# A change to a kernel

A Trainium2 kernel in raw Bass. Each change is traced through the code before it is run; then its result is given, and at the end why.

## The inputs

From the reference program:

~~~python
D_MODEL = 1024
BATCH = 1
SEQ = 256
DEPTH = 2
D_MIX = D_MODEL
CONV_CH = D_MIX // 2
SGU_CH = D_MIX - CONV_CH
CONV_GROUPS = 8
SGU_HEADS = 4
SGU_HEAD_DIM = SGU_CH // SGU_HEADS
CONV_WIDTH = 31
CHUNK = 128
D_IN = 2 * CONV_CH + 2 * SGU_CH
D_FF = 2816
N_EXPERTS = 8
TOP_K = 2
N_DENSE = (DEPTH + 1) // 2
N_MOE = DEPTH // 2
EPS = 1e-6
DEPTH_2 = 1
N_META = 16
BLOCK = 128
PAD = BLOCK - N_META
HEAD_DIM = 64
SB_HEADS = 8
SB_WIDTH = SB_HEADS * HEAD_DIM
SWA_Q_HEADS = 16
SWA_KV_HEADS = 2
SWA_GROUP = SWA_Q_HEADS // SWA_KV_HEADS
SWA_WIDTH = SWA_Q_HEADS * HEAD_DIM
SWA_KV_WIDTH = SWA_KV_HEADS * HEAD_DIM
WINDOW = 128
ROPE_THETA = 10000.0
RMS_EPS = 1e-6
SPLITS = (SB_WIDTH, SB_WIDTH, SB_WIDTH, SWA_WIDTH, SWA_KV_WIDTH, SWA_KV_WIDTH, SB_WIDTH, SWA_WIDTH, D_MODEL, D_MODEL)
IN_COLS = sum(SPLITS)
_drawn_inputs = setup_inputs
def setup_inputs(seed=0):
    out = dict(first_inputs(seed))
    for name, value in second_inputs(seed + 1).items():
        if name != "x":
            out[name + "_2"] = value
    return out
def setup_inputs(seed=0):
    import zlib
    import numpy as np
    out = dict(_drawn_inputs(seed))
    spreads = {}
    factors = {'conv_nb': 3.478,
     'sgu_nb': 3.863,
     'norm_gain_2': 7.977,
     'attn_sinks_2': 8.0,
     'final_norm_gain_2': 2.707}
    for name, (base, spread) in spreads.items():
        noise = np.random.default_rng([zlib.crc32(name.encode()), seed]).standard_normal(out[name].shape)
        drawn = base * np.exp(spread * noise) if base else spread * noise
        out[name] = __import__('jax').numpy.asarray(drawn.astype(out[name].dtype))
    for name, factor in factors.items():
        out[name] = (out[name] * factor).astype(out[name].dtype)
    return out
~~~

## The kernel

This version passes the check below. Parts that the changes do not touch are left out, as marked.

~~~python
import numpy as np
import concourse.bass as bass
from concourse import mybir
F32 = mybir.dt.float32
F32R = mybir.dt.float32r
BF16 = mybir.dt.bfloat16
I32 = mybir.dt.int32
ALU = mybir.AluOpType
ACT = mybir.ActivationFunctionType
AX = mybir.AxisListType
P = 128
T = 256
NB = T // P
D = 1024
KT = D // P
# ... lines 16 to 22 left out
NE = 8
EPS = 1e-6
# ... lines 25 to 30 stand in the diff
GW = 704
TW = 352
LAYER_CHUNKS = MIX_CHUNKS + FFN_CHUNKS
MOE0 = LAYER_CHUNKS + MIX_CHUNKS
SLOTB = 2560
BCH_IN, BCH_SB, BCH_SW, BCH_OUT = 20, 2, 4, 4
Q2W = 320
META = 16
HD = 64
SBH, SWH, KVH = 8, 16, 2
SBW = SBH * HD
SWW = SWH * HD
KVW = KVH * HD
O_SBQ, O_SBK, O_SBV, O_SWQ = 0, 512, 1024, 1536
O_SWK, O_SWV, O_SBZ, O_SWZ = 2560, 2688, 2816, 3328
O_GSB, O_GSW = 4352, 5376
IN2 = 6400
QKV = O_SBZ
def constants():
# ... lines 50 to 63 left out
    before = (i[:, None] < i[None, :]).astype(float)
# ... lines 65 to 67 left out
    upto = -(i[:, None] >= i[None, :]).astype(float)
# ... lines 69 to 71 left out
    meta = np.full((P, P), NEG)
# ... lines 73 to 85 left out
def model_program(nc, a, out):
# ... lines 87 to 90 left out
    def place(name, shape, dt, cursor=None):
        cur = at if cursor is None else cursor
        t = nc.alloc_sbuf_tensor_at(name, list(shape), dt, offset=cur[0])
        cur[0] += nbytes(shape, dt)
        return t
    ring_at = at[0]
    raw = place("raw", [P, RAWS, SLOT], F32)
    high = place("high", [P, SPLITS, SLOT], F32R)
# ... lines 99 to 105 stand in the diff
    x = place("x", [P, NB, D], F32)
    xT_hi = place("xT_hi", [P, KT, T], F32R)
    xT_lo = place("xT_lo", [P, KT, T], F32R)
    gain = place("gain", [P, D], F32)
# ... lines 110 to 120 left out
    R0 = at[0]
    assert R0 + 56320 <= nc.sbuf_usable_end, (R0, nc.sbuf_usable_end)
    xn = nc.alloc_sbuf_tensor_at("xn", [P, NB, D], F32, offset=R0)
    cur = [R0 + 8192]
# ... lines 125 to 150 left out
    cur = [R0]
# ... lines 152 to 155 left out
    cur = [R0]
# ... lines 157 to 166 left out
    cur = [nc.sbuf_usable_end // 32 * 32 - 2112]
    croute = place("croute", [P, 2 * P + NE * NE + NE], F32, cur)
    before, ones = croute[:, 0:P], croute[:, P:2 * P]
# ... lines 170 to 175 left out
    cur = [R0 + 22528]
# ... lines 177 to 188 left out
    which = place("which", [P, 3, NE], F32, cur)
    planf = place("planf", [P, 4], F32, cur)
    dots = place("dots", [P, 3, 5, NE], F32, cur)
    assert cur[0] <= R0 + 22528 + 11264, cur
    meta_kv = place("meta_kv", [P, 1280], F32, spare)
# ... lines 194 to 204 stand in the diff
    sbkTm = place("sbkTm", [P, SBH // 2, 2, META], F32, cur)
    swkk = place("swkk", [P, NB, 2 * KVW], F32, cur)
    swkT = place("swkT", [P, KVH, T], F32, cur)
    swkTm = place("swkTm", [P, KVH, META], F32, cur)
# ... lines 209 to 217 left out
    work = cur[0]
    rtmp = place("rtmp", [P, (SWH + KVH) * HD], F32, [work])
    cur = [work]
    sb_a = place("sb_a", [P, 2, 3 * P], F32, cur)
    sb_m_ = place("sb_m", [P, 2, 3 * P], F32, cur)
# ... lines 223 to 227 left out
    sb_am = place("sb_am", [META, 2 * T], F32, left)
    sb_mm = place("sb_mm", [META, 2 * T], F32, left)
    sb_wm = place("sb_wm", [META, 2 * T], F32, left)
    assert left[0] <= ring_end, (left, ring_end)
# ... lines 232 to 240 stand in the diff
    merged = qkv[:, :, O_SBK:O_SBK + D]
    ps = nc.alloc_psum_tensor("ps", [P, 8, 512], F32)
    TP = (4, 5)
    DOWN = (6, 7, 0, 1)
    def f(t):
        return t.bitcast(F32)
    def sem(name):
# ... lines 248 to 254 stand in the diff
    region_free = sem("region_free")
    small_landed, gain_b_landed = sem("small_landed"), sem("gain_b_landed")
# ... lines 257 to 323 left out
    def slot_view(ring, s, rows, width, kt=None):
        return ring[:, s, 0:rows * width].rearrange("p (t n) -> p t n", t=rows)
    def load(sp, c, src):
        if c >= RAWS:
            sp.wait_ge(lo_made, c - RAWS + 1)
        rows, width = src.shape[1], src.shape[2]
        sp.dma_start(slot_view(raw, c % RAWS, rows, width), src).then_inc(w_landed[c % RAWS], 16)
    def load_item(sp, i, j, src):
        sp.wait_ge(lo_made, chunk(i, j - RAWS + 1))
        rows, width = src.shape[1], src.shape[2]
        sp.dma_start(slot_view(raw, j % RAWS, rows, width), src).then_inc(w_landed[j % RAWS], 16)
    def make_high(act, c):
        act.wait_ge(w_landed[c % RAWS], 16 * (c // RAWS + 1))
        if c >= SPLITS:
            act.wait_ge(w_used, c - SPLITS + 1)
        n = words(c)
        nc.scalar.activation(high[:, c % SPLITS, 0:n], raw[:, c % RAWS, 0:n], ACT.Copy).then_inc(hi_made, 1)
    def make_high_item(act, i, j):
        act.wait_ge(w_landed[j % RAWS], 16 * (MOE0 // RAWS + j // RAWS + 1) + i * (16 * FFN_CHUNKS // RAWS))
        act.wait_ge(w_used, chunk(i, j - SPLITS + 1))
        n = words(chunk(0, j))
        nc.scalar.activation(high[:, j % SPLITS, 0:n], raw[:, j % RAWS, 0:n], ACT.Copy).then_inc(hi_made, 1)
# ... lines 346 to 356 left out
        for _ in range(count):
            nc.tensor.transpose(ps[:, bank, 0:P], ident, ident)
    def three(out, xh, xl, wh, wl, first, last):
        nc.tensor.matmul(out, xh, wh, start=first, stop=False)
        nc.tensor.matmul(out, xh, wl, start=False, stop=False)
        return nc.tensor.matmul(out, xl, wh, start=False, stop=last)
    def row_product(hT, lT, tiles, s, acc_of, blocks, first, last, rings=None, done=None):
        hr, lr = rings or (high, low)
        wh, wl = (slot_view(r, s, len(tiles), D) for r in (hr, lr))
# ... lines 366 to 382 left out
    BATCHES = ((0, 4), (4, 8), (8, 11), (11, 15), (15, 19), (19, 22))
# ... lines 384 to 389 left out
        return next(n for n, (lo, hi) in enumerate(BATCHES) if lo <= tile < hi)
    NORMS = 7
    xm_landed, meta_sum, meta_std, meta_made = sem("xm_landed"), sem("meta_sum"), sem("meta_std"), sem("meta_made")
    mt_zero, mt_filled, mt_hi_made, mt_lo_made = sem("mt_zero"), sem("mt_filled"), sem("mt_hi_made"), sem("mt_lo_made")
    masks_made = sem("masks_made")
    bz_read, meta_read = sem("bz_read"), sem("meta_read")
    rope_made, qk_filled, qk_made = sem("rope_made"), sem("qk_filled"), sem("qk_made")
    sbz_filled, sb_log_made, sb_m_made, sbs_filled, sb_w_made, sbo_filled, sbo_made = (
        sem("sbz_filled"), sem("sb_log_made"), sem("sb_m_made"), sem("sbs_filled"), sem("sb_w_made"),
        sem("sbo_filled"), sem("sbo_made"))
    sc_filled, max_made, prob_made, sink_made, den_made = (
# ... lines 401 to 407 stand in the diff
    ANG = 2 * P + P + 4 * P
    def angle(n, which):
        return csec[:, ANG + 2 * HD * n + HD * which:ANG + 2 * HD * n + HD * which + HD]
    def words_b(c):
        return KT * Q2W if c < BCH_IN else 2 * D
# ... lines 413 to 425 stand in the diff
        return 2 + 2 * b + half
    def second_loads(sp, n_items):
        sp.wait_ge(w_used, chunk(n_items, 0) - 4)
        sp.dma_start(xm[:, :], a["meta_tokens_2"]).then_inc(xm_landed, 16)
# ... lines 430 to 437 stand in the diff
                n = c - BCH_IN
# ... lines 439 to 445 stand in the diff
        sp.wait_ge(out_written, 32)
    def second_small_loads(pool):
# ... lines 448 to 450 left out
        pool.memset(sbkTm[:, :, :, :], 0.0).then_inc(mt_zero, 1)
# ... lines 452 to 457 left out
    def second_scalar(act, n_items, prepare, norm_std, xt_high):
        steps = [0]
        def step(ins):
            steps[0] += 1
            ins.then_inc(act_steps, 1)
            act.wait_ge(act_steps, steps[0])
        made = [0]
# ... lines 465 to 475 stand in the diff
        norm_std(4, 0)
        norm_std(4, 1)
        act.wait_ge(xm_landed, 16)
        nc.scalar.activation(xm_junk[:, :], xm[:, :], ACT.Square, accum_out=meta_s[:, 0:1]).then_inc(meta_sum, 1)
        act.wait_ge(meta_sum, 1)
        nc.scalar.activation(meta_s[:, 1:2], meta_s[:, 0:1], ACT.Sqrt, bias=eps[0:META, 0:1], scale=1.0 / D).then_inc(meta_std, 1)
# ... lines 482 to 487 left out
        nc.scalar.activation(mT_hi[:, :, 0:META], ps[:, 2, 0:KT * META].rearrange("p (t n) -> p t n", t=KT),
                             ACT.Copy).then_inc(mt_hi_made, 1)
        xt_high(4, 0)
        xt_high(4, 1)
        for q in range(9):
            high_upto(q + 2)
            act.wait_ge(bw_used, q + 1)
            w = min(Q2W, QKV - q * Q2W)
# ... lines 496 to 504 stand in the diff
            pair = bank.rearrange("p (t n) -> p t n", t=2)
            if n < 2:
                nc.scalar.activation(sbqT[:, 2 * n:2 * n + 2, :], pair, ACT.Copy, scale=HD ** -0.5).then_inc(qk_made, 1)
            elif n < 4:
                nc.scalar.activation(sbkT[:, 2 * n - 4:2 * n - 2, :], pair, ACT.Copy).then_inc(qk_made, 1)
            elif n == 4:
# ... lines 511 to 513 left out
                nc.scalar.activation(swkTm[:, :, :], bank[:, 4 * META:6 * META].rearrange("p (t n) -> p t n", t=2),
                                     ACT.Copy).then_inc(qk_made, 1)
            elif n == 5:
                nc.scalar.activation(swkT[:, :, :], pair, ACT.Copy).then_inc(qk_made, 1)
# ... lines 518 to 545 stand in the diff
            if w:
                act.wait_ge(pt_filled, 4 * w)
            for n in range(8):
                ins = nc.scalar.activation(prob[:, n, :], ps[:, sw_place(n)[0], sw_place(n)[1]:sw_place(n)[1] + T], ACT.Exp,
                                           bias=nmax[:, n:n + 1], accum_out=den[:, n:n + 1])
                ins.then_inc(prob_made, 1)
# ... lines 552 to 582 stand in the diff
                                         ACT.Copy).then_inc(ot_hi, 1)
        xt_high(5, 0)
        xt_high(5, 1)
        high_upto(23)
# ... lines 587 to 595 left out
    def second_vector(dve, n_items, step, norm_sum, norm_apply, xt_low):
        made = [0]
        def low_upto(c):
            while made[0] <= min(c, 29):
# ... lines 600 to 606 stand in the diff
        norm_sum(4)
        norm_apply(4, x, 0)
# ... lines 609 to 612 left out
        nc.vector.scalar_tensor_tensor(xm[:, :], xm[:, :], meta_s[:, 2:3], gain_b[0:META, :], ALU.mult, ALU.mult).then_inc(meta_made, 1)
# ... lines 614 to 619 left out
        nc.vector.tensor_tensor(mT_lo[:, :, 0:META], ps[:, 2, 0:KT * META].rearrange("p (t n) -> p t n", t=KT),
                                f(mT_hi[:, :, 0:META]), ALU.subtract).then_inc(mt_lo_made, 1)
        xt_low(4, 0)
        xt_low(4, 1)
        for q in range(9):
            low_upto(q + 2)
            if q in META_TILES:
                lo, hi, to = META_TILES[q]
# ... lines 628 to 634 stand in the diff
            s = src.rearrange("p (h d) -> p h d", h=heads)
            tmp = rtmp[0:rows, 0:heads * HD].rearrange("p (h d) -> p h d", h=heads)
# ... lines 637 to 643 left out
        step(nc.vector.tensor_copy(swkm[:, :].rearrange("p (g u d) -> p g u d", g=KVH, u=2),
                                   meta_kv[0:META, 1024:1152].rearrange("p (g o d) -> p g o d", g=KVH, o=1)
                                   .to_broadcast([META, KVH, 2, HD])))
        for b in range(NB):
            rotate(P, qkv[:, b, O_SWQ:O_SWV], SWH + KVH, b)
# ... lines 649 to 667 stand in the diff
            step(nc.vector.tensor_reduce(mx[:, :].rearrange("p (q r) -> p r q", r=2),
                                         ps[:, 0:4, :].rearrange("p (r a) (u n) -> p r (a u) n", r=2, u=2), AX.X, ALU.max))
            step(nc.vector.tensor_tensor(mx[:, :], mx[:, :], sinks[:, 8 * g:8 * g + 8], ALU.max))
            if w:
                dve.wait_ge(den_made, w)
            nc.vector.tensor_scalar(nmax[:, :], mx[:, :], -1.0, None, ALU.mult).then_inc(max_made, 1)
# ... lines 674 to 677 left out
            for fl in (1, 3):
                k = 4 * w + fl
                dve.wait_ge(pt_filled, k + 1)
                if k >= 2:
                    dve.wait_ge(pv_done, k - 1)
# ... lines 683 to 710 stand in the diff
                                            f(sbT_hi[:, 2 * m:2 * m + 2, :]), ALU.subtract).then_inc(ot_lo, 1)
        xt_low(5, 0)
        xt_low(5, 1)
        low_upto(23)
        for b in range(NB):
# ... lines 716 to 729 stand in the diff
        xt_low(6, 0)
        xt_low(6, 1)
        low_upto(29)
        def add_last(b):
            for half_ in range(2):
                part = x[:, b, half_ * 512:half_ * 512 + 512]
                if b == 0:
                    dve.wait_ge(acc_ready, 4)
                else:
                    dve.wait_ge(bw_used, BCH_IN + BCH_SB + BCH_SW + BCH_OUT)
                nc.vector.tensor_tensor(part, part, ps[:, DOWN[2 * b + half_], :], ALU.add).then_inc(x2_made, 1)
        add_last(0)
        norm_apply(6, xn, 0)
        add_last(1)
# ... lines 744 to 750 stand in the diff
        for k in range(KT):
            mm = nc.tensor.transpose(ps[:, 2, k * META:k * META + META], xm[:, k * P:k * P + P], ident[0:META, 0:META])
        mm.then_inc(mt_filled, 1)
        keep_warm(3, 16)
        norm_transposes(5, 4, 0)
# ... lines 756 to 789 stand in the diff
            if n >= 2:
                pe.wait_ge(qk_made, n - 1)
            bank = TP[n % 2]
# ... lines 793 to 798 left out
            else:
                for t in range(2):
                    for b in range(NB):
                        if n < 4:
                            first = (O_SBQ if n < 2 else O_SBK) + (2 * (n % 2) + t) * P
                            src = qkv[:, b, first:first + P]
                        elif n == 5:
                            src = swkk[:, b, t * P:t * P + P]
                        else:
                            first = O_SWQ + (2 * (n - 6) + t) * P
                            src = qkv[:, b, first:first + P]
                        mm = nc.tensor.transpose(ps[:, bank, (2 * t + b) * P:(2 * t + b + 1) * P], src, ident)
            mm.then_inc(qk_filled, 1)
        pe.wait_ge(qk_made, 10)
# ... lines 813 to 841 stand in the diff
            pe.wait_ge(sb_w_made, 2 * p + 2)
            for r in range(2):
                c = HD * (2 * p + r)
                v0, v1 = (qkv[:, b, O_SBV + c:O_SBV + c + HD] for b in range(NB))
                vm = meta_kv[0:META, 512 + c:512 + c + HD]
                o0, o1 = (ps[:, 6 + b, c:c + HD] for b in range(NB))
                nc.tensor.matmul(o0, sb_w[:, r, 0:P], v0, start=True, stop=False)
                nc.tensor.matmul(o0, sb_wm[:, r * T:r * T + P], vm, start=False, stop=True)
                nc.tensor.matmul(o1, sb_w[:, r, P:T], v0, start=True, stop=False)
                nc.tensor.matmul(o1, sb_w[:, r, T:3 * P], v1, start=False, stop=False)
# ... lines 852 to 863 stand in the diff
                pe.wait_ge(prob_made, 8 * w)
            else:
                pe.wait_ge(sb_w_made, 8)
            for n in range(8):
                bank, c = sw_place(n)
# ... lines 869 to 879 left out
        def pt_fill(w, fl):
# ... lines 881 to 885 left out
            pe.wait_ge(prob_made, 8 * w + 2 * fl + 2)
# ... lines 887 to 891 left out
        def sw_output(w, fl):
            b, g = w // 2, w % 2
# ... lines 894 to 907 stand in the diff
                else:
                    nc.tensor.matmul(o, pt[:, k % 2, 2 * n * P:2 * n * P + P], qkv[:, 0, vc:vc + HD], start=True, stop=False)
# ... lines 910 to 936 stand in the diff
        def branch(c, tiles, hT, lT, acc, first, last):
            pe.wait_ge(blo_made, c + 1)
            out_last = c == BCH_IN + BCH_SB + BCH_SW + BCH_OUT - 1
            mm = row_product(hT, lT, tiles, c % SPLITS, acc, NB, first, last, (highb, lowb), acc_ready if out_last else None)
# ... lines 941 to 948 stand in the diff
            branch(BCH_IN + BCH_SB + n, (2 * n, 2 * n + 1), xT_hi, xT_lo, merge_bank, n == 0, n == BCH_SW - 1)
        pe.wait_ge(merged_made, 8)
        big_transposes(lambda b, k: merged[:, b, k * P:k * P + P])
# ... lines 952 to 974 left out
    with nc.Block() as block:
        @block.sync
        def _(sp):
            for b in range(NB):
                sp.dma_start(x[:, b, :], a["x"][0, b * P:b * P + P, :]).then_inc(x_landed[b], 16)
            sp.dma_start(gain[:, :], a["norm_mix"][0:1, :].to_broadcast([P, D])).then_inc(gain_landed[0], 16)
            sp.dma_start(small[:, :], a["c_small"]).then_inc(small_landed, 16)
# ... lines 982 to 996 left out
            sp.wait_ge(routed, 1)
# ... lines 998 to 1005 left out
        def _(pool):
            def load_gain(n, src):
                pool.wait_ge(xn_made, 2 * n)
                pool.dma_start(gain[:, :], src.to_broadcast([P, D])).then_inc(gain_landed[1], 16)
# ... lines 1010 to 1019 left out
            def diagonals(l):
                pool.wait_ge(prep_made, 2 * l + 2)
                for k in range(TAPS):
# ... lines 1023 to 1025 left out
                    ins = pool.tensor_scalar(diag[:, k, :], ident, w, None, ALU.mult)
                ins.then_inc(diag_made, 1)
            def sgu_gain(l):
                for b in range(NB):
                    pool.wait_ge(vnorm_made, NB * SH * l + SH * (b + 1))
                    pool.tensor_tensor(v[:, b, :], v[:, b, :], sgu_g[:, :], ALU.mult).then_inc(vg_made, 1)
                    pool.wait_ge(vg_made, NB * l + b + 1)
                    pool.tensor_tensor(v[:, b, :], v[:, b, :], sgu_o[:, :], ALU.add).then_inc(vn_made, 1)
# ... lines 1034 to 1052 left out
        def _(act):
            made = [0]
            tables = [0]
            def high_upto(c):
                while made[0] <= c:
                    make_high(act, made[0])
                    made[0] += 1
# ... lines 1060 to 1077 left out
            def mixer(l):
# ... lines 1079 to 1096 left out
                for n in range(NB * SH):
                    act.wait_ge(vnorm_ready, l + 1)
                    b, hh = n // SH, n % SH
                    part = v[:, b, hh * P:hh * P + P]
# ... lines 1101 to 1122 left out
                for m in range(2):
                    act.wait_ge(yn_made, 2 * l + m + 1)
                    for t in (2 * m, 2 * m + 1):
                        ins = nc.scalar.activation(sq[:, t, :], yT[:, t, :], ACT.Silu, scale=cols[:, 8 + t:9 + t],
# ... lines 1127 to 1178 left out
            def item(i, mh, finish):
# ... lines 1180 to 1186 left out
                for j in range(3, FFN_CHUNKS + 2):
# ... lines 1188 to 1198 left out
                    if c in AFTER_T:
                        n = AFTER_T[c]
                        lo, hi = BATCHES[n]
# ... lines 1202 to 1228 left out
        def _(dve):
            made = [0]
            steps = [0]
            def low_upto(c):
                while made[0] <= c:
                    make_low(dve, made[0])
                    made[0] += 1
            def step(ins):
                steps[0] += 1
                ins.then_inc(dve_steps, 1)
                dve.wait_ge(dve_steps, steps[0])
# ... lines 1240 to 1258 left out
            def add_output(n, b):
                for half in range(2):
                    part = x[:, b, half * 512:half * 512 + 512]
# ... lines 1262 to 1276 left out
            def mixer(l):
# ... lines 1278 to 1294 left out
                def conv(first_tap, last_tap):
                    for k in range(first_tap, last_tap):
                        for n, t in enumerate(DVE_TILES, base + len(DVE_TILES) * k):
                            w = cols[:, 16 + TAPS * t + k:17 + TAPS * t + k]
                            src = cT[:, t, k:k + T]
                            if k == 0:
                                dve.wait_ge(ct_made, 2 * l + t // 2 + 1)
                                ins = nc.vector.tensor_scalar(yT[:, t, :], src, w, cols[:, 4 + t:5 + t], ALU.mult, ALU.add)
                            else:
                                dve.wait_ge(conv_step, n - len(DVE_TILES) + 1)
                                ins = nc.vector.scalar_tensor_tensor(yT[:, t, :], src, w, yT[:, t, :], ALU.mult, ALU.add)
# ... lines 1306 to 1324 left out
                for b in range(NB):
                    dve.wait_ge(sp_filled, 2 * l + b + 1)
                    dve.wait_ge(u_made, 2 * l + b + 1)
                    for hh in range(SH):
                        part = u[:, b, hh * P:hh * P + P]
# ... lines 1330 to 1784 left out
~~~

## The check

Each version is built for the chip and then run in the instruction-level simulator with its race detector on. The run must end, and the outputs must be finite and agree with the reference within bounds. A version can fail by a data race, a semaphore race, a deadlock, NaN or inf, wrong values, a read of memory that it has not written, or a refusal by the build. The simulator fills memory that was never written with NaN and refuses most reads of bytes that still belong to an earlier tile. The race detector takes semaphore waits and drains, with what follows from them, as order. Queue order serves between TensorE's matmuls and transposes, except in the row-tile case below; on another engine it does not order a compute instruction's write after an earlier compute instruction's read, whatever the distance. It also counts as data races, when nothing orders them, two engines on one PSUM bank and 32-partition quadrant, reads included; two matmuls from different row tiles of one tiling mode into one bank and quadrant; and two Pool instructions in which different Q7 cores both read or both write the same 16 partitions, the cores being counted from each operand's start partition. A wait on an engine's compute instruction covers its earlier compute instructions. Most reads of SBUF or PSUM bytes last written under another tensor's name are refused, padding included.

## Change 1, to the kernel above

~~~diff
--- before.py
+++ after.py
@@ -25,6 +25,7 @@
 ITEMS = NE + (2 * T) // (P + 1)
 NEG = -1e30
 RAWS, SPLITS = 4, 3
+RAWSB = 3
 SLOT = 3072
 MIX_CHUNKS = 12
 FFN_CHUNKS = 24
@@ -99,7 +100,7 @@
     low = place("low", [P, SPLITS, SLOT], F32R)
     ring_end = at[0]
     curb = [ring_at]
-    rawb = place("rawb", [P, RAWS, SLOTB], F32, curb)
+    rawb = place("rawb", [P, RAWSB, SLOTB], F32, curb)
     highb = place("highb", [P, SPLITS, SLOTB], F32R, curb)
     lowb = place("lowb", [P, SPLITS, SLOTB], F32R, curb)
     spare = curb
@@ -194,11 +195,12 @@
     mT_hi = place("mT_hi", [P, KT, P], F32R, spare)
     mT_lo = place("mT_lo", [P, KT, P], F32R, spare)
     swqT_at = [spare[0] - 8192]
+    z_sw = place("z_sw", [P, NB, SWW], F32, spare)
     assert spare[0] <= ring_end, (spare, ring_end)
     swqT = place("swqT", [P, SWH // 2, T], F32, swqT_at)
     cur = [R0]
     qkv = place("qkv", [P, NB, QKV], F32, cur)
-    sbz = place("sbz", [P, NB, Q2W], F32, cur)
+    z_sb = place("z_sb", [P, NB, SBW], F32, cur)
     gates_at = cur[0]
     sbqT = place("sbqT", [P, SBH // 2, T], F32, cur)
     sbkT = place("sbkT", [P, SBH // 2, T], F32, cur)
@@ -232,9 +234,9 @@
     pt = place("pt", [P, 2, 4 * P], F32, [spare[0]])
     xm = place("xm", [META, D], F32, [R0 + 22528])
     gain_b = place("gain_b", [P, D], F32, [R0 + 22528 + 4096])
-    xm_junk = place("xm_junk", [META, D], F32, [R0 + 33792])
+    xm_junk = place("xm_junk", [META, D], F32, [work])
     cur = [gates_at]
-    gsig = place("gsig", [P, NB, 2 * D], F32, cur)
+    gsig = place("gsig", [P, 2, NB, D], F32, cur)
     sbT_hi = place("sbT_hi", [P, SBW // P, T], F32R, cur)
     sbT_lo = place("sbT_lo", [P, SBW // P, T], F32R, cur)
     assert cur[0] <= nc.sbuf_usable_end
@@ -248,7 +250,7 @@
         return nc.alloc_semaphore(name)
     w_landed = [sem(f"w_landed{s}") for s in range(RAWS)]
     hi_made, lo_made, w_used = sem("hi_made"), sem("lo_made"), sem("w_used")
-    wb_landed = [sem(f"wb_landed{s}") for s in range(RAWS)]
+    wb_landed = [sem(f"wb_landed{s}") for s in range(RAWSB)]
     bhi_made, blo_made, bw_used = sem("bhi_made"), sem("blo_made"), sem("bw_used")
     x_landed = [sem(f"x_landed{b}") for b in range(NB)]
     gain_landed = [sem("gain0_landed"), sem("gain_landed")]
@@ -401,7 +403,7 @@
         sem("sc_filled"), sem("max_made"), sem("prob_made"), sem("sink_made"), sem("den_made"))
     pt_filled, pt_act, pt_dve, pv_done, swo_made = (
         sem("pt_filled"), sem("pt_act"), sem("pt_dve"), sem("pv_done"), sem("swo_made"))
-    zs_made, zmul_made, gs_made = sem("zs_made"), sem("zmul_made"), sem("gs_made")
+    block_ready, swz_made = sem("block_ready"), sem("swz_made")
     ot_filled, ot_hi, ot_lo = sem("ot_filled"), sem("ot_hi"), sem("ot_lo")
     merged_made, x2_made, out_written = sem("merged_made"), sem("x2_made"), sem("out_written")
     upto, minus_ones = csec[:, 0:P], csec[:, P:2 * P]
@@ -413,13 +415,18 @@
     META_TILES = {1: (192, 320, 0), 2: (0, 320, 128), 3: (0, 320, 448), 4: (0, 256, 768), 8: (0, 256, 1024)}
     META_ORDER = sorted(META_TILES)
     SBO, SWO = O_SBQ, O_SWQ
-    def gates_of(q):
+    def gate_pieces(q):
         out = []
-        for kind, start, width, to in (("z", O_SBZ, SBW, SBO), ("z", O_SWZ, SWW, SWO), ("g", O_GSB, 2 * D, 0)):
+        for func, start, width, target in ((ACT.Silu, O_SBZ, SBW, lambda b: z_sb[:, b, :]), (ACT.Silu, O_SWZ, SWW, lambda b: z_sw[:, b, :]),
+                                           (ACT.Sigmoid, O_GSB, D, lambda b: gsig[:, 0, b, :]),
+                                           (ACT.Sigmoid, O_GSB + D, D, lambda b: gsig[:, 1, b, :])):
             lo, hi = max(start, q * Q2W), min(start + width, (q + 1) * Q2W)
             if lo < hi:
-                out.append((kind, lo - q * Q2W, hi - q * Q2W, to + lo - start))
+                out.append((func, lo - q * Q2W, hi - q * Q2W, [target(b)[:, lo - start:hi - start] for b in range(NB)]))
         return out
+    SW_FIRST = 13
+    SB_BANKS = (2, 2, 0, 2)
+    SB_META = (4, 4, 5, 4)
     def sw_place(n):
         return 2 * (n % 2) + n // 4, (n // 2 % 2) * T
     def merge_bank(b, half):
@@ -430,8 +437,8 @@
         sp.dma_start(gain_b[:, :], a["norm_gain_2"][0:1, :].to_broadcast([P, D])).then_inc(gain_b_landed, 16)
         sp.wait_ge(lo_made, chunk(n_items, 0))
         for c in range(BCH_IN + BCH_SB + BCH_SW + BCH_OUT):
-            if c >= RAWS:
-                sp.wait_ge(blo_made, c - RAWS + 1)
+            if c >= RAWSB:
+                sp.wait_ge(blo_made, c - RAWSB + 1)
             if c < BCH_IN:
                 src = a["w_in_2"][0, :, c * Q2W:c * Q2W + Q2W].rearrange("(t p) n -> p t n", p=P)
             else:
@@ -439,7 +446,7 @@
                 w, n = ((a["w_branch_sb_2"], n) if n < BCH_SB else (a["w_branch_swa_2"], n - BCH_SB)
                         if n < BCH_SB + BCH_SW else (a["w_out_2"], n - BCH_SB - BCH_SW))
                 src = w[0, 2 * n * P:(2 * n + 2) * P, :].rearrange("(t p) n -> p t n", p=P)
-            sp.dma_start(slot_view(rawb, c % RAWS, src.shape[1], src.shape[2]), src).then_inc(wb_landed[c % RAWS], 16)
+            sp.dma_start(slot_view(rawb, c % RAWSB, src.shape[1], src.shape[2]), src).then_inc(wb_landed[c % RAWSB], 16)
         for b in range(NB):
             sp.wait_ge(xn_made, 2 * NORMS - 1 + b)
             sp.dma_start(out[0, b * P:b * P + P, :], xn[:, b, :]).then_inc(out_written, 16)
@@ -465,11 +472,11 @@
         def high_upto(c):
             while made[0] <= min(c, 29):
                 c1 = made[0]
-                act.wait_ge(wb_landed[c1 % RAWS], 16 * (c1 // RAWS + 1))
+                act.wait_ge(wb_landed[c1 % RAWSB], 16 * (c1 // RAWSB + 1))
                 if c1 >= SPLITS:
                     act.wait_ge(bw_used, c1 - SPLITS + 1)
                 n = words_b(c1)
-                nc.scalar.activation(highb[:, c1 % SPLITS, 0:n], rawb[:, c1 % RAWS, 0:n], ACT.Copy).then_inc(bhi_made, 1)
+                nc.scalar.activation(highb[:, c1 % SPLITS, 0:n], rawb[:, c1 % RAWSB, 0:n], ACT.Copy).then_inc(bhi_made, 1)
                 made[0] += 1
         prepare(ACT.Sqrt)
         act.wait_ge(tp_freed, fill_no(n_items, 4))
@@ -496,9 +503,19 @@
             for b in range(NB):
                 ins = nc.scalar.activation(qkv[:, b, q * Q2W:q * Q2W + w], ps[:, 2 * (q % 2) + b, 0:w], ACT.Copy)
                 if q == 8:
-                    nc.scalar.activation(sbz[:, b, 0:Q2W - w], ps[:, 2 * (q % 2) + b, w:Q2W], ACT.Silu).then_inc(zs_made, 1)
-                else:
-                    ins.then_inc(bz_read, 1)
+                    ins = nc.scalar.activation(z_sb[:, b, 0:Q2W - w], ps[:, 2 * (q % 2) + b, w:Q2W], ACT.Silu)
+                ins.then_inc(bz_read, 1)
+        def read_block(q, b, bank):
+            for func, lo, hi, targets in gate_pieces(q):
+                ins = nc.scalar.activation(targets[b], ps[:, bank, lo:hi], func)
+            ins.then_inc(bz_read, 1)
+        def read_tile(q):
+            act.wait_ge(bw_used, q + 1)
+            for b in range(NB):
+                read_block(q, b, 2 * (q % 2) + b)
+        for q in (9, 10):
+            high_upto(q + 2)
+            read_tile(q)
         for n in range(10):
             act.wait_ge(qk_filled, n + 1)
             bank = ps[:, TP[n % 2], :]
@@ -518,28 +535,38 @@
             else:
                 nc.scalar.activation(swqT[:, 2 * n - 12:2 * n - 10, :], pair, ACT.Copy, scale=HD ** -0.5).then_inc(qk_made, 1)
         def sb_log(p):
-            s = 3 * (p % 2)
+            s, meta = SB_BANKS[p], SB_META[p]
             act.wait_ge(sbz_filled, p + 1)
             if p:
                 act.wait_ge(sb_m_made, 2 * p)
             nc.scalar.activation(sb_a[:, :, :], ps[:, s:s + 2, 0:3 * P], ACT.Abs)
-            step(nc.scalar.activation(sb_am[:, :], ps[0:META, s + 2, :], ACT.Abs))
+            step(nc.scalar.activation(sb_am[:, :], ps[0:META, meta, :], ACT.Abs))
             nc.scalar.activation(sb_a[:, :, :], sb_a[:, :, :], ACT.Exp, scale=-1.0)
             step(nc.scalar.activation(sb_am[:, :], sb_am[:, :], ACT.Exp, scale=-1.0))
             nc.scalar.activation(sb_a[:, :, :], sb_a[:, :, :], ACT.Ln, bias=one[:, 0:1]).then_inc(sb_log_made, 1)
             nc.scalar.activation(sb_am[:, :], sb_am[:, :], ACT.Ln, bias=one[0:META, 0:1]).then_inc(sb_log_made, 1)
         def sb_weights(p):
-            s = 3 * (p % 2)
+            s, meta = SB_BANKS[p], SB_META[p]
             act.wait_ge(sbs_filled, p + 1)
             if p:
                 act.wait_ge(sbo_filled, p)
             nc.scalar.activation(sb_w[:, :, :], ps[:, s:s + 2, 0:3 * P], ACT.Exp).then_inc(sb_w_made, 1)
-            nc.scalar.activation(sb_wm[:, :], ps[0:META, s + 2, :], ACT.Exp).then_inc(sb_w_made, 1)
-        high_upto(11)
+            nc.scalar.activation(sb_wm[:, :], ps[0:META, meta, :], ACT.Exp).then_inc(sb_w_made, 1)
+        high_upto(13)
         sb_log(0)
-        for p in range(1, 4):
-            sb_log(p)
-            sb_weights(p - 1)
+        act.wait_ge(bw_used, 12)
+        for b in range(NB):
+            read_block(11, b, b)
+        sb_weights(0)
+        high_upto(14)
+        sb_log(1)
+        act.wait_ge(bw_used, 13)
+        for b in range(NB):
+            read_block(12, b, b)
+        sb_weights(1)
+        sb_log(2)
+        sb_log(3)
+        sb_weights(2)
         sb_weights(3)
         for w in range(4):
             act.wait_ge(max_made, 2 * w + 2)
@@ -552,31 +579,23 @@
             nc.scalar.activation(esink[:, :], esink[:, :], ACT.Exp).then_inc(sink_made, 1)
             for fl in (0, 2):
                 k = 4 * w + fl
+                if w < 3 and fl == 0:
+                    act.wait_ge(block_ready, w + 1)
+                    read_block(SW_FIRST + w, 0, 7)
                 act.wait_ge(pt_filled, k + 1)
                 if k >= 2:
                     act.wait_ge(pv_done, k - 1)
                 nc.scalar.activation(pt[:, 0, :], ps[:, TP[0], :], ACT.Copy).then_inc(pt_act, 1)
-        zs = [2]
-        gs = [0]
-        for q in range(9, BCH_IN):
+            if w < 3:
+                act.wait_ge(bw_used, SW_FIRST + w + 1)
+                read_block(SW_FIRST + w, 1, 7)
+                high_upto(SW_FIRST + w + 2)
+        for q in range(SW_FIRST + 3, BCH_IN):
             high_upto(q + 2)
-            act.wait_ge(bw_used, q + 1)
-            for kind, lo, hi, to in gates_of(q):
-                for b in range(NB):
-                    src = ps[:, 2 * (q % 2) + b, lo:hi]
-                    if kind == "z":
-                        act.wait_ge(zmul_made, zs[0] // 2)
-                        ins = nc.scalar.activation(sbz[:, b, lo:hi], src, ACT.Silu)
-                        ins.then_inc(zs_made, 1)
-                    else:
-                        if not gs[0]:
-                            act.wait_ge(swo_made, 4)
-                        ins = nc.scalar.activation(gsig[:, b, to:to + hi - lo], src, ACT.Sigmoid)
-                        ins.then_inc(gs_made, 1)
-                        gs[0] += 1
-                if kind == "z":
-                    zs[0] += 2
-            if q == 12:
+            if q == SW_FIRST + 3:
+                act.wait_ge(swo_made, 4)
+            read_tile(q)
+            if q == SW_FIRST + 3:
                 for m in range(2):
                     act.wait_ge(ot_filled, m + 1)
                     nc.scalar.activation(sbT_hi[:, 2 * m:2 * m + 2, :], ps[:, TP[m], :].rearrange("p (t n) -> p t n", t=2),
@@ -600,7 +619,7 @@
                 c1 = made[0]
                 dve.wait_ge(bhi_made, c1 + 1)
                 n = words_b(c1)
-                nc.vector.tensor_tensor(lowb[:, c1 % SPLITS, 0:n], rawb[:, c1 % RAWS, 0:n], f(highb[:, c1 % SPLITS, 0:n]),
+                nc.vector.tensor_tensor(lowb[:, c1 % SPLITS, 0:n], rawb[:, c1 % RAWSB, 0:n], f(highb[:, c1 % SPLITS, 0:n]),
                                         ALU.subtract).then_inc(blo_made, 1)
                 made[0] += 1
         dve.wait_ge(tp_freed, fill_no(n_items, 4))
@@ -628,7 +647,7 @@
                 k = META_ORDER.index(q)
                 dve.wait_ge(bw_used, q + 1)
                 nc.vector.tensor_copy(meta_kv[0:META, to:to + hi - lo], ps[0:META, 6 + k % 2, 0:hi - lo]).then_inc(meta_read, 1)
-        dve.wait_ge(zs_made, 2)
+        dve.wait_ge(bz_read, 18)
         dve.wait_ge(second_landed, 32)
         half = HD // 2
         def rotate(rows, src, heads, n):
@@ -649,19 +668,21 @@
             nc.vector.tensor_copy(swkk[:, b, :].rearrange("p (g u d) -> p g u d", g=KVH, u=2),
                                   qkv[:, b, O_SWK:O_SWV].rearrange("p (g o d) -> p g o d", g=KVH, o=1)
                                   .to_broadcast([P, KVH, 2, HD])).then_inc(rope_made, 1)
-        low_upto(11)
+        low_upto(12)
         def sb_m(p):
-            s = 3 * (p % 2)
+            s, meta = SB_BANKS[p], SB_META[p]
             if p:
                 dve.wait_ge(sbs_filled, p)
             dve.wait_ge(sb_log_made, 2 * p + 2)
             nc.vector.scalar_tensor_tensor(sb_m_[:, :, :], ps[:, s:s + 2, 0:3 * P], 0.0, sb_a[:, :, :], ALU.max, ALU.add).then_inc(sb_m_made, 1)
-            nc.vector.scalar_tensor_tensor(sb_mm[:, :], ps[0:META, s + 2, :], 0.0, sb_am[:, :], ALU.max, ALU.add).then_inc(sb_m_made, 1)
+            nc.vector.scalar_tensor_tensor(sb_mm[:, :], ps[0:META, meta, :], 0.0, sb_am[:, :], ALU.max, ALU.add).then_inc(sb_m_made, 1)
         for p in range(4):
             sb_m(p)
+            if p < 2:
+                low_upto(13 + p)
         for b in range(NB):
             dve.wait_ge(sbo_filled, 4)
-            nc.vector.tensor_copy(qkv[:, b, SBO:SBO + SBW], ps[:, 6 + b, :]).then_inc(sbo_made, 1)
+            nc.vector.tensor_tensor(qkv[:, b, SBO:SBO + SBW], ps[:, 6 + b, :], z_sb[:, b, :], ALU.mult).then_inc(sbo_made, 1)
         for w in range(4):
             b, g = w // 2, w % 2
             dve.wait_ge(sc_filled, w + 1)
@@ -683,28 +704,18 @@
                 nc.vector.tensor_copy(pt[:, 1, :], ps[:, TP[1], :]).then_inc(pt_dve, 1)
             dve.wait_ge(pv_done, 4 * w + 4)
             dve.wait_ge(den_made, w + 1)
-            nc.vector.tensor_tensor(qkv[:, b, SWO + 512 * g:SWO + 512 * g + 512].rearrange("p (h d) -> p h d", h=8),
-                                    ps[:, 6 + w % 2, :].rearrange("p (h d) -> p h d", h=8),
+            part = qkv[:, b, SWO + 512 * g:SWO + 512 * g + 512]
+            nc.vector.tensor_tensor(part.rearrange("p (h d) -> p h d", h=8), ps[:, 6, :].rearrange("p (h d) -> p h d", h=8),
                                     rden[:, :].rearrange("p (h o) -> p h o", o=1).to_broadcast([P, 8, HD]),
                                     ALU.mult).then_inc(swo_made, 1)
-        zs = [0]
-        def gate_output(q):
-            for kind, lo, hi, to in gates_of(q):
-                if kind != "z":
-                    continue
-                zs[0] += 2
-                dve.wait_ge(zs_made, zs[0])
-                if zs[0] == 2:
-                    dve.wait_ge(sbo_made, 2)
-                    dve.wait_ge(swo_made, 4)
-                off = lo if q != 8 else 0
-                nc.vector.tensor_tensor(qkv[:, :, to:to + hi - lo], qkv[:, :, to:to + hi - lo], sbz[:, :, off:off + hi - lo],
-                                        ALU.mult).then_inc(zmul_made, 1)
-        gate_output(8)
-        for q in range(9, BCH_IN):
+            dve.wait_ge(swo_made, w + 1)
+            dve.wait_ge(bz_read, 2 * (11 if w == 0 else SW_FIRST) + 2)
+            nc.vector.tensor_tensor(part, part, z_sw[:, b, 512 * g:512 * g + 512], ALU.mult).then_inc(swz_made, 1)
+            if w < 3:
+                low_upto(SW_FIRST + w + 2)
+        for q in range(SW_FIRST + 3, BCH_IN):
             low_upto(q + 2)
-            gate_output(q)
-            if q == 12:
+            if q == SW_FIRST + 3:
                 for m in range(2):
                     dve.wait_ge(ot_hi, m + 1)
                     nc.vector.tensor_tensor(sbT_lo[:, 2 * m:2 * m + 2, :], ps[:, TP[m], :].rearrange("p (t n) -> p t n", t=2),
@@ -716,14 +727,14 @@
             for half_ in range(2):
                 c = slice(half_ * 512, half_ * 512 + 512)
                 dve.wait_ge(bw_used, BCH_IN + BCH_SB)
-                dve.wait_ge(gs_made, gs_total)
-                nc.vector.tensor_tensor(merged[:, b, c], ps[:, DOWN[2 * b + half_], :], gsig[:, b, c], ALU.mult).then_inc(merged_made, 1)
+                dve.wait_ge(bz_read, 2 * BCH_IN)
+                nc.vector.tensor_tensor(merged[:, b, c], ps[:, DOWN[2 * b + half_], :], gsig[:, 0, b, c], ALU.mult).then_inc(merged_made, 1)
         low_upto(25)
         low_upto(27)
         for b in range(NB):
             for half_ in range(2):
                 c = slice(half_ * 512, half_ * 512 + 512)
-                g2 = gsig[:, b, D + half_ * 512:D + half_ * 512 + 512]
+                g2 = gsig[:, 1, b, c]
                 dve.wait_ge(bw_used, BCH_IN + BCH_SB + BCH_SW)
                 step(nc.vector.tensor_tensor(g2, ps[:, merge_bank(b, half_), :], g2, ALU.mult))
                 nc.vector.tensor_tensor(merged[:, b, c], merged[:, b, c], g2, ALU.add).then_inc(merged_made, 1)
@@ -744,7 +755,6 @@
         dve.wait_ge(x2_made, 4)
         norm_sum(6)
         norm_apply(6, xn, 1)
-    gs_total = 2 * sum(kind == "g" for q in range(9, BCH_IN) for kind, *_ in gates_of(q))
     def second_tensor(pe, n_items, norm_transposes):
         keep_warm(3, 16)
         pe.wait_ge(meta_made, 1)
@@ -756,34 +766,31 @@
         norm_transposes(5, 4, 1)
         pe.wait_ge(mt_lo_made, 1)
         pe.wait_ge(xt_lo, 20)
-        def input_tile(q):
+        def tile_block(q, b, bank, kts):
+            wh, wl = (slot_view(r, q % SPLITS, KT, Q2W) for r in (highb, lowb))
+            for k in kts:
+                mm = three(ps[:, bank, 0:Q2W], xT_hi[:, k, b * P:b * P + P], xT_lo[:, k, b * P:b * P + P],
+                           wh[:, k, :], wl[:, k, :], k == 0, k == KT - 1)
+            return mm
+        def input_tile(q, first_bank=None):
             pe.wait_ge(blo_made, q + 1)
-            if q >= 2:
-                pe.wait_ge(*read_of(q - 2))
-            wh, wl = (slot_view(r, q % SPLITS, KT, Q2W) for r in (highb, lowb))
             if q in META_TILES:
                 lo, hi, _ = META_TILES[q]
                 n = META_ORDER.index(q)
+                wh, wl = (slot_view(r, q % SPLITS, KT, Q2W) for r in (highb, lowb))
                 if n >= 2:
                     pe.wait_ge(meta_read, n - 1)
                 for k in range(KT):
                     three(ps[:, 6 + n % 2, 0:hi - lo], mT_hi[:, k, :], mT_lo[:, k, :], wh[:, k, lo:hi], wl[:, k, lo:hi],
                           k == 0, k == KT - 1)
-            for k in range(KT):
-                for b in range(NB):
-                    mm = three(ps[:, 2 * (q % 2) + b, 0:Q2W], xT_hi[:, k, b * P:b * P + P], xT_lo[:, k, b * P:b * P + P],
-                               wh[:, k, :], wl[:, k, :], k == 0, k == KT - 1)
+            for b in range(NB):
+                mm = tile_block(q, b, (2 * (q % 2) if first_bank is None else first_bank) + b, range(KT))
             mm.then_inc(bw_used, 1)
-        def read_of(q):
-            if q < 8:
-                return bz_read, 2 * q + 2
-            if q == 8:
-                return zs_made, 2
-            pieces = [(k, t) for t in range(8, q + 1) for k, *_ in gates_of(t)]
-            last = gates_of(q)[-1][0]
-            count = 2 * sum(k == last for k, _ in pieces)
-            return (zs_made, count) if last == "z" else (gs_made, count)
-        for q in range(9):
+        def wait_read(q):
+            pe.wait_ge(bz_read, 2 * q + 2)
+        for q in range(11):
+            if q >= 2:
+                wait_read(q - 2)
             input_tile(q)
         pe.wait_ge(rope_made, 2)
         for n in range(10):
@@ -813,29 +820,33 @@
         pe.wait_ge(masks_made, 3)
         mmx = dict(skip_group_check=True)
         def sb_scores(p):
-            s = 3 * (p % 2)
-            if p >= 2:
-                pe.wait_ge(sb_w_made, 2 * p - 2)
+            s, meta = SB_BANKS[p], SB_META[p]
+            if p == 0:
+                wait_read(9)
+            elif p == 2:
+                wait_read(12)
+            else:
+                pe.wait_ge(sb_w_made, 2 if p == 1 else 4)
             for r in range(2):
                 rows = slice(64 * r, 64 * r + 64)
                 nc.tensor.matmul(ps[:, s + r, 0:T], sbkT[rows, p, 0:P], sbqT[rows, p, :], start=True, stop=False, **mmx)
                 nc.tensor.matmul(ps[:, s + r, T:3 * P], sbkT[rows, p, P:T], sbqT[rows, p, P:T], start=False, stop=False, **mmx)
                 nc.tensor.matmul(ps[:, s + r, 0:P], identb[:, :], sbm[:, :], start=False, stop=False, **mmx)
                 nc.tensor.matmul(ps[:, s + r, T:3 * P], identb[:, :], sbm[:, :], start=False, stop=False, **mmx)
-                mm = nc.tensor.matmul(ps[0:META, s + 2, r * T:r * T + T], sbkTm[:, p, r, :], sbqT[:, p, :],
+                mm = nc.tensor.matmul(ps[0:META, meta, r * T:r * T + T], sbkTm[:, p, r, :], sbqT[:, p, :],
                                       start=(r == 0), stop=False, **mmx)
             mm.then_inc(sbz_filled, 1)
         def sb_suffix(p):
-            s = 3 * (p % 2)
+            s, meta = SB_BANKS[p], SB_META[p]
             pe.wait_ge(sb_m_made, 2 * p + 2)
             for r in range(2):
                 nc.tensor.matmul(ps[:, s + r, 0:T], upto, sb_m_[:, r, 0:T], start=False, stop=False, **mmx)
                 nc.tensor.matmul(ps[:, s + r, T:3 * P], upto, sb_m_[:, r, T:3 * P], start=False, stop=False, **mmx)
                 nc.tensor.matmul(ps[:, s + r, P:T], minus_ones, sb_m_[:, r, T:3 * P], start=False, stop=True, **mmx)
                 c = r * T
-                nc.tensor.matmul(ps[0:META, s + 2, c:c + T], upto[0:META, 0:META], sb_mm[:, c:c + T], start=False, stop=False, **mmx)
-                nc.tensor.matmul(ps[0:META, s + 2, c:c + T], minus_ones[:, 0:META], sb_m_[:, r, 0:T], start=False, stop=False, **mmx)
-                mm = nc.tensor.matmul(ps[0:META, s + 2, c + P:c + T], minus_ones[:, 0:META], sb_m_[:, r, T:3 * P],
+                nc.tensor.matmul(ps[0:META, meta, c:c + T], upto[0:META, 0:META], sb_mm[:, c:c + T], start=False, stop=False, **mmx)
+                nc.tensor.matmul(ps[0:META, meta, c:c + T], minus_ones[:, 0:META], sb_m_[:, r, 0:T], start=False, stop=False, **mmx)
+                mm = nc.tensor.matmul(ps[0:META, meta, c + P:c + T], minus_ones[:, 0:META], sb_m_[:, r, T:3 * P],
                                       start=False, stop=True, **mmx)
             mm.then_inc(sbs_filled, 1)
         def sb_output(p):
@@ -852,12 +863,23 @@
                 mm = nc.tensor.matmul(o1, sb_wm[:, r * T + P:r * T + T], vm, start=False, stop=True)
             mm.then_inc(sbo_filled, 1)
         sb_scores(0)
+        wait_read(10)
+        input_tile(11, 0)
+        sb_suffix(0)
+        pe.wait_ge(blo_made, 13)
+        wait_read(11)
+        tile_block(12, 0, 0, range(KT))
+        sb_output(0)
         sb_scores(1)
-        for p in range(4):
-            sb_suffix(p)
-            sb_output(p)
-            if p + 2 < 4:
-                sb_scores(p + 2)
+        tile_block(12, 1, 1, range(KT)).then_inc(bw_used, 1)
+        sb_suffix(1)
+        sb_scores(2)
+        sb_output(1)
+        sb_scores(3)
+        sb_suffix(2)
+        sb_output(2)
+        sb_suffix(3)
+        sb_output(3)
         def sw_scores(w):
             b, g = w // 2, w % 2
             if w:
@@ -894,14 +916,14 @@
             k = 4 * w + fl
             pe.wait_ge(pt_act if k % 2 == 0 else pt_dve, k // 2 + 1)
             if fl == 0:
-                if w >= 2:
-                    pe.wait_ge(swo_made, w - 1)
+                if w:
+                    pe.wait_ge(swo_made, w)
                 else:
-                    pe.wait_ge(sbo_made, w + 1)
+                    pe.wait_ge(sbo_made, 1)
             vc = O_SWV + HD * g
             for n in range(2):
                 c = HD * (2 * fl + n)
-                o = ps[:, 6 + w % 2, c:c + HD]
+                o = ps[:, 6, c:c + HD]
                 if b == 0:
                     nc.tensor.matmul(o, pt[0:META, k % 2, 2 * n * P:2 * n * P + P], meta_kv[0:META, 1152 + HD * g:1152 + HD * g + HD],
                                      start=True, stop=False)
@@ -910,27 +932,41 @@
                 mm = nc.tensor.matmul(o, pt[:, k % 2, (2 * n + 1) * P:(2 * n + 2) * P], qkv[:, b, vc:vc + HD],
                                       start=False, stop=True)
             mm.then_inc(pv_done, 1)
+        def gate_block(w, b):
+            if w < 3:
+                q = SW_FIRST + w
+                pe.wait_ge(blo_made, q + 1)
+                if w == 0 and b == 0:
+                    pe.wait_ge(sbo_made, 2)
+                else:
+                    pe.wait_ge(bz_read, 2 * q + b)
+                tile_block(q, b, 7, range(KT)).then_inc(bw_used if b else block_ready, 1)
         for w in range(4):
             sw_scores(w)
+            gate_block(w, 0)
             pt_fill(w, 0)
             pt_fill(w, 1)
             sw_output(w, 0)
+            gate_block(w, 1)
             pt_fill(w, 2)
             sw_output(w, 1)
             pt_fill(w, 3)
             sw_output(w, 2)
             sw_output(w, 3)
-        for q in range(9, BCH_IN):
+        pe.wait_ge(prob_made, 32)
+        for q in range(SW_FIRST + 3, BCH_IN):
+            if q >= SW_FIRST + 5:
+                wait_read(q - 2)
             input_tile(q)
-            if q == 12:
-                pe.wait_ge(zmul_made, 1 + sum(k == "z" for t in range(9, 11) for k, *_ in gates_of(t)))
+            if q == SW_FIRST + 3:
+                pe.wait_ge(sbo_made, 2)
                 for m in range(2):
                     for t in range(2):
                         for b in range(NB):
                             first = SBO + (2 * m + t) * P
                             mm = nc.tensor.transpose(ps[:, TP[m], (2 * t + b) * P:(2 * t + b + 1) * P], qkv[:, b, first:first + P], ident)
                     mm.then_inc(ot_filled, 1)
-        pe.wait_ge(zmul_made, sum(k == "z" for t in range(8, BCH_IN) for k, *_ in gates_of(t)))
+        pe.wait_ge(swz_made, 4)
         pe.wait_ge(ot_lo, 2)
         big_transposes(lambda b, k: qkv[:, b, SWO + k * P:SWO + k * P + P])
         pe.wait_ge(xt_lo, 24)
@@ -941,8 +977,7 @@
             mm.then_inc(bw_used, 1)
         def down_bank(b, half):
             return DOWN[2 * b + half]
-        pe.wait_ge(*read_of(19))
-        pe.wait_ge(*read_of(18))
+        wait_read(BCH_IN - 1)
         for n in range(BCH_SB):
             branch(BCH_IN + n, (2 * n, 2 * n + 1), sbT_hi, sbT_lo, down_bank, n == 0, n == BCH_SB - 1)
         for n in range(BCH_SW):
~~~

### Trace

1. Hunks in order.
 - `RAWSB = 3`; `rawb` goes from 4 to 3 slots, and `wb_landed` and its modulo follow in the SP, ACT and DVE loops.
 - `z_sw` (8192 bytes) enters `spare`; `z_sb` (4096) replaces `sbz` (2560); `xm_junk` moves to `work`; `gsig` becomes `[P, 2, NB, D]`.
 - `gate_pieces` replaces `gates_of`; semaphores `block_ready` and `swz_made` come, `zs_made`, `zmul_made` and `gs_made` go.
 - ACT: every input tile counts `bz_read`. Tiles 9 and 10 are read before the transposes, 11 and 12 inside the SB part, 13 to 15 inside the SWA part on bank 7, 16 to 19 after it.
 - SB banks become (2,2,0,2) with meta banks (4,4,5,4).
 - DVE: SB and SWA outputs are multiplied by z at once.
 - PE: `tile_block`, `gate_block`; PV stays on bank 6.

2. Ring space. `raw`, `high` and `low` take 49152+36864+36864 = 122880 bytes. The new `curb` takes 3·30720 = 92160; `meta_kv` 5120, `mT_hi` and `mT_lo` 8192 and `z_sw` 8192 bring it to 113664. Formerly it was 115712, so `pt` and the `left` tensors gain 2048 bytes. `swqT_at` is computed before `z_sw`, so `swqT` (8192) still covers exactly `mT_hi` and `mT_lo`, last read at meta tile 8, before the transposes. Closed.

3. R0 space. `qkv` is 22528, so `z_sb` covers R0+22528..26624, exactly `xm`, which PE finishes reading before `mt_filled`, long before q=8. `gates_at` is R0+26624; `sbqT` covers `gain_b`, which DVE has read by then. `gsig` and `sbT` end at R0+51200, inside the 56320 that the code asserts. The `work` tensors shift by 1536; lines 209 to 217 and 223 to 227 are left out, so that total cannot be formed. `sbkTm` moves to R0+34816..35328, and `xm_junk` to `work` clears it. The wait ahead of the Pool memset stands in lines 448 to 450, left out.

4. Ring of three. SP for c=3 waits `blo_made` 1, for c=12 waits 10, for c=13 waits 11. DVE reaches `blo_made` 11 in `low_upto(10)` during q=8, so chunk 13 can load before the rope work. ACT's `high_upto(12)` at q=10 needs `bw_used` 10, which is PE tile 9, needing `bz_read` 16 and `blo_made` 10. Each slot has one DMA in flight, because its next load waits on the low pass of the previous one. No cycle.

5. Pieces. z_sb spans 2816..3328: q=8 writes columns 0:64 (w=256), q=9 64:384, q=10 384:512. z_sw: q=10 0:192, q=11 192:512, q=12 512:832, q=13 832:1024. gsig starts inside q=13 (4352 < 4480). Can q=13 to 15 then write `gsig` before `swo_made` 4 and hit live data? They write `gsig[:, 0, b, 0:768]`, bytes 0..3072 and 4096..7168 from `gates_at`: `sbqT` and `sbkT`, 4096 each. Their last readers are in `sb_scores(3)`, and ACT waits `block_ready` or `bw_used`, incremented by later PE matmuls. `gsig[:, 1]`, over `sbkTm` and the SWA tensors, starts at q=16, after `act.wait_ge(swo_made, 4)`. The question closes there.

6. Counts. Each tile adds two to `bz_read`, all from ACT in order, so tile q is read at 2q+2. At q=8 the Silu carries the increment, after the copy in the same queue. DVE's `bz_read` 18 equals the old `zs_made` 2. `bw_used` gets one increment per q, on block 1 for tiles 12 to 15.

7. SB by hand. `sb_scores(0)` waits `bz_read` 20 for banks 2 and 3; bank 4 is free by `qk_made` 10. Tile 11 takes banks 0 and 1 after 22 and `blo_made` 12, which `low_upto(12)` gives. `sb_suffix(0)` waits DVE's 2. Tile 12 block 0 waits 24 and `blo_made` 13. ACT: `sb_log(0)`, read 11, `sb_weights(0)`, `high_upto(14)` (`bw_used` 12), `sb_log(1)`. `sb_scores(1)` reuses 2, 3, 4 after `sb_w_made` 2; DVE's `sb_m(0)` came before that suffix. Block 1 of tile 12 then gives `bw_used` 13, ACT reads 12, and `sb_scores(2)` on 0, 1, 5 waits 26. `sb_scores(3)` waits `sb_w_made` 4, placed after `sb_output(1)`, which needs the same.

8. Does ACT's order `sb_log(2)`, `sb_log(3)`, `sb_weights(2)` block? `sb_log(3)` needs `sbz_filled` 4, issued before `sb_suffix(2)`, and `sb_m_made` 6, which needs `sbs_filled` 2 and `sb_log_made` 6. Both arrive. `sb_weights(2)` then needs `sbs_filled` 3 and `sbo_filled` 2. No cycle. While DVE reads 0, 1, 5 in `sb_m(2)`, ACT reads 2, 3, 4. The Trainium skill's PSUM page makes any two engines on one bank and quadrant a collision, reads included; no such overlap appears.

9. SB output. `qkv = ps[:, 6 + b, :] * z_sb`: one PSUM input, legal for VectorE under the same page. z_sb's last write is ordered through PE's `wait_read(10)` before `sbo_filled` 4.

10. SWA trip w=0. PE: scores into 0 to 3 after `sb_w_made` 8; `gate_block(0,0)` waits `sbo_made` 2, so bank 7 is free, and `blo_made` 14, made after `sb_m(0)`. ACT waits `block_ready` 1, reads, `bz_read` 27; `gate_block(0,1)` waits 2·13+1 = 27; ACT waits `bw_used` 14, reads, 28. ACT's fl=2 waits `pt_filled` 3, after that block on PE, and PE needs the earlier read and `pt_act` 1, which ACT's fl=0 gives before. `high_upto(15)` waits `bw_used` 13. DVE multiplies w=0 after `bz_read` 24 (columns 0:512 end at q=11), then `low_upto(15)`.

11. Trips w=1 and w=2. `gate_block(1,0)` waits `bz_read` 28 and `blo_made` 15; w=2 waits `blo_made` 16, made at the end of DVE's w=0. PV on bank 6 alone waits `swo_made` w; DVE gets there from `pv_done` 4w, already issued. w=1 multiplies columns 512:1024 after 28, tile 13 complete. The in-place multiply waits `swo_made` w+1, meeting the VectorE page's warning on same-engine read-after-write.

12. Tail. PE waits `prob_made` 32, freeing 0 to 3 (DVE's max preceded). Tile 16 uses 0, 1, tile 17 uses 2, 3, and 18 waits `wait_read(16)`. ACT's c=18 needs `bw_used` 16, given by w=2. Transposes into 4 and 5 wait `sbo_made` 2; PE already waited `pt_act` and `pt_dve` 8. `swz_made` 4 precedes the SWO transposes. `wait_read(19)` covers 0, 1, 2, 3; ahead of the SWO transposes, bank 6 is covered by `swz_made` and bank 7 by the earlier `wait_read(16)`. DVE's merge waits 40.

13. Weighing. No printed line gives a fault. The riskiest new access is the early `gsig` write over `sbqT` and `sbkT`, closed by `act.wait_ge(block_ready, w + 1)` after PE's last SB scores. What remains is unseen: the `work` total, grown by 1536 bytes, and the wait before the `sbkTm` memset at its new address. The forecast is a pass.

Verdict before the run: it passes the check (chance of passing: 78 in 100).

### Result

The version passed the check.

## Why change 1 passed

A near version failed with a data race:

~~~text
RaceCondition: Single-core race (core 0)
WRITE(xm_junk_159) without proper synchronization with prior op WRITE(sbkTm_130) which is Pool instruction #102, but this WRITE is only synchronized with Pool instructions through #97.
Prior Instruction I-864 :  PL Memset out=[dt.float32@sbkTm_130_set:[[128, 128], [1, 128]]] mode=Const constant=0  update:S[mt_zero]++1
Current Instruction I-1814 : ACT Activation wait:S[xm_landed]>=16 out=[dt.float32@xm_junk_159_set:[[1024, 16], [1, 1024]], dt.float32@meta_s_141_set:[[4, 16], [1, 1]]] in=[dt.float32@xm_157_set:[[1024, 16], [1, 1024]], 0, 1, 0] func=ActivationFunctionType.Square  update:S[meta_sum]++1
~~~

From that version to this one:

~~~diff
--- before.py
+++ after.py
@@ -235,5 +235,5 @@
     xm = place("xm", [META, D], F32, [R0 + 22528])
     gain_b = place("gain_b", [P, D], F32, [R0 + 22528 + 4096])
-    xm_junk = place("xm_junk", [META, D], F32, [R0 + 33792])
+    xm_junk = place("xm_junk", [META, D], F32, [work])
     cur = [gates_at]
     gsig = place("gsig", [P, 2, NB, D], F32, cur)
@@ -581,5 +581,5 @@
                 k = 4 * w + fl
                 if w < 3 and fl == 0:
-                    act.wait_ge(block_ready, 2 * w + 1)
+                    act.wait_ge(block_ready, w + 1)
                     read_block(SW_FIRST + w, 0, 7)
                 act.wait_ge(pt_filled, k + 1)
~~~

The place that could most easily have broken is the address of `sbkTm`. `z_sb` takes 4096 bytes where `sbz` took 2560, so `sbkTm` moves by 1536, from R0+33280..33792 to R0+34816..35328. In the kernel before the change `xm_junk` began exactly where `sbkTm` ended, at R0+33792; that adjacency protected it. Left there, its 4096 bytes on 16 partitions run to R0+37888, over `sbkTm`.

The line that keeps it right is `xm_junk = place("xm_junk", [META, D], F32, [work])`, since `work` lies past `sbkTm`, `swkk`, `swkT` and `swkTm`.

The near version kept `[R0 + 33792]`. Its message names the pair: the Pool memset I-864 writing `sbkTm`, and the ACT Square I-1814 writing `xm_junk`, ordered only after Pool #97 while the memset is #102. The deciding rule is the message's: two engines' writes to the same bytes need synchronization. The Square waits `xm_landed`, which is not `mt_zero`.

The other differing line is not tested by that message. `block_ready` gets one increment per trip, three in all, so waiting for `2 * w + 1` asks for 3 at w=1. PE cannot reach the third before ACT copies `pt`, so a deadlock is likely, not run.

On a chip. No chip run of this version is shown, and a pass in the simulator leaves that open.

The trace in hindsight. The forecast was right. Step 3 decided it: it placed `sbkTm` at R0+34816..35328 and noted that `xm_junk` at `work` clears it. On recount one sentence of step 8 is false: ACT does not read banks 2, 3 and 4 while DVE reads 0, 1 and 5 in `sb_m(2)`, because `sb_log(3)` first waits `sb_m_made` 6, which `sb_m(2)` completes. The pair that can overlap is `sb_m(3)` on 2, 3, 4 and `sb_weights(2)` on 0, 1, 5, on separate banks, so the step's conclusion stands. Step 10 checks `block_ready` for w=0 only; steps 11 and 12 do not recheck ACT's waits for 2 and 3, which `gate_block(1,0)` and `gate_block(2,0)` supply.

Step 2's gain for the `left` tensors, step 3's `work` total and the wait before the memset rest on left-out lines. The pass settles for the simulator that the build accepts the space and that the memset at its new address raises no race.

To carry over. When a buffer in a cursor-placed SBUF region grows, recompute every later address and compare it with tensors placed at fixed offsets in the same region, checking which semaphore orders each new overlap.
